# A change to a kernel

A Trainium2 kernel in raw Bass for eight cores. Each change is traced through the code before it is run; then its result is given, and at the end why.

## The inputs

From the reference program:

~~~python
D_MODEL = 1024
BATCH = 8
SEQ = 2048
DEPTH = 1
DEC_BATCH = 128
DEC_SEQ = 8
D_CONF = D_MODEL
CONF_K = 31
D_RNN = 5 * D_MODEL // 4
RNN_BLOCKS = 8
RNN_BLK = D_RNN // RNN_BLOCKS
RNN_K = 4
LRU_C = 8.0
D_FF = 3 * D_MODEL
FFN_K = 3
N_MOD = 6
EPS = 1e-6
IN_SPLITS = [D_CONF, 2 * D_CONF, 2 * D_CONF + D_RNN, 2 * D_CONF + 2 * D_RNN, 2 * D_CONF + 2 * D_RNN + D_MODEL]
D_IN = 2 * D_CONF + 2 * D_RNN + 2 * D_MODEL
def setup_inputs(seed: int = 0) -> dict:
    key = jax.random.key(seed)
    ks = jax.random.split(key, 40)
    f32 = jnp.float32
    nrm = lambda k, shape, scale: jax.random.normal(k, shape, f32) * scale
    L = DEPTH
    u_a = jax.random.uniform(ks[0], (L, D_RNN), f32, 0.9, 0.999)
    s = u_a ** (1.0 / LRU_C)
    lru_lambda = jnp.log(s / (1.0 - s))
    return {
        "x_prompt": nrm(ks[1], (BATCH, SEQ, D_MODEL), 1.0),
        "x_sample": nrm(ks[2], (DEC_BATCH, DEC_SEQ, D_MODEL), 1.0),
        "state_conf_conv": nrm(ks[3], (L, DEC_BATCH, CONF_K - 1, D_CONF), 0.5),
        "state_rnn_conv": nrm(ks[4], (L, DEC_BATCH, RNN_K - 1, D_RNN), 0.5),
        "state_rnn_h": nrm(ks[5], (L, DEC_BATCH, D_RNN), 0.5),
        "state_ffn_conv": nrm(ks[6], (L, DEC_BATCH, FFN_K - 1, 2 * D_FF), 0.5),
        "c_prompt": nrm(ks[7], (BATCH, D_MODEL), 1.0),
        "c_sample": nrm(ks[8], (DEC_BATCH, D_MODEL), 1.0),
        "w_ada": nrm(ks[9], (L, D_MODEL, N_MOD * D_MODEL), 0.5 * D_MODEL ** -0.5),
        "b_ada": nrm(ks[10], (L, N_MOD * D_MODEL), 0.02),
        "g_norm1": 1.0 + nrm(ks[11], (L, D_MODEL), 0.02),
        "w_in": nrm(ks[12], (L, D_MODEL, D_IN), D_MODEL ** -0.5),
        "w_conf_dw": nrm(ks[13], (L, CONF_K, D_CONF), CONF_K ** -0.5),
        "b_conf_dw": nrm(ks[14], (L, D_CONF), 0.02),
        "g_conf_ln": 1.0 + nrm(ks[15], (L, D_CONF), 0.02),
        "b_conf_ln": nrm(ks[16], (L, D_CONF), 0.02),
        "w_conf_out": nrm(ks[17], (L, D_CONF, D_MODEL), D_CONF ** -0.5),
        "w_rnn_conv": nrm(ks[18], (L, RNN_K, D_RNN), RNN_K ** -0.5),
        "b_rnn_conv": nrm(ks[19], (L, D_RNN), 0.02),
        "w_rg": nrm(ks[20], (L, RNN_BLOCKS, RNN_BLK, RNN_BLK), RNN_BLK ** -0.5),
        "b_rg": nrm(ks[21], (L, D_RNN), 0.02),
        "w_ig": nrm(ks[22], (L, RNN_BLOCKS, RNN_BLK, RNN_BLK), RNN_BLK ** -0.5),
        "b_ig": nrm(ks[23], (L, D_RNN), 0.02),
        "lru_lambda": lru_lambda,
        "w_rnn_out": nrm(ks[24], (L, D_RNN, D_MODEL), D_RNN ** -0.5),
        "w_out": nrm(ks[25], (L, D_MODEL, D_MODEL), D_MODEL ** -0.5),
        "g_norm2": 1.0 + nrm(ks[26], (L, D_MODEL), 0.02),
        "w_up": nrm(ks[27], (L, D_MODEL, 2 * D_FF), D_MODEL ** -0.5),
        "w_ffn_dw": nrm(ks[28], (L, FFN_K, 2 * D_FF), FFN_K ** -0.5),
        "b_ffn_dw": nrm(ks[29], (L, 2 * D_FF), 0.02),
        "w_down": nrm(ks[30], (L, D_FF, D_MODEL), D_FF ** -0.5),
        "g_final": 1.0 + nrm(ks[31], (D_MODEL,), 0.02),
    }
~~~

## The kernel

This version passes the check below. Parts that the changes do not touch are left out, as marked.

~~~python
import contextlib
import numpy as np
import concourse.bass as bass
import concourse.mybir as mybir
from concourse.bass_utils import run_bass_kernel_spmd
F32 = mybir.dt.float32
BF16 = mybir.dt.bfloat16
AF = mybir.ActivationFunctionType
ALU = mybir.AluOpType
NCORES = 8
D = 1024
T = 2048
NS = 16
TS = 8
DR = 1280
DFF = 3072
NPASS = 2
EPS = 1e-6
KC = 31
PVO = {}
_o = 0
for _n, _w in [("g1", 8), ("g2", 8), ("gf", 8), ("bcd", 8), ("gln", 8), ("bln", 8),
# ... lines 23 to 26 left out
NPV = _o
STO = {}
# ... lines 29 to 33 left out
NST = _o
def gate_klist():
    out = []
    for j in range(10):
        lo, hi = 128 * j, 128 * j + 127
        g_lo, g_hi = lo // 160, hi // 160
        k_lo, k_hi = (160 * g_lo) // 128, (160 * g_hi + 159) // 128
        out.append(list(range(k_lo, k_hi + 1)))
    return out
KLIST = gate_klist()
PW = (896, 1152)
W = (1024, 1152)
CBASE = (0, 1024)
NCMAX = 1152
class Tile:
    def __init__(self, t, c0, cn, ns):
        self.t, self.c0, self.cn, self.ns = t, c0, cn, ns
        self.pn = cn - ns
    def of(self, buf, ch):
        return buf[:, ch, self.c0:self.c0 + self.cn]
NB = (4 + 112 + NS * 5, 4 + 144)
NV = (128, 144)
NW = (192, 144)
LTILES = ((0, 512), (512, 512)), ((0, 432), (432, 432), (864, 288))
TILES = ([Tile(0, 0, 512, 0), Tile(1, 512, 512, 128)], [Tile(t, 384 * t, 384, 0) for t in range(3)])
def by_phase(ap, n):
    return ap.rearrange("p (q n) -> p n q", n=n)
def by_sample(ap):
    return ap.rearrange("p (s t) -> p s t", t=TS)
class Counts:
    def __init__(self, known=None):
        self.known = known
        self.n = {}
        self.at_ = {}
        self.sems = {}
    def up(self, sem, *key):
        self.n[sem] = self.n.get(sem, 0) + 1
        self.at_[key] = (sem, self.n[sem])
        return 1
    def landed(self, sem, *key):
        self.n[sem] = self.n.get(sem, 0) + 16
        self.at_[key] = (sem, self.n[sem])
        return 16
    def also(self, key, *other):
        self.at_[other] = self.at_[key]
    def at(self, *key):
        if self.known is None:
            return self.sems["none"], 0
        sem, v = self.known[key]
        return self.sems[sem], v
class Gate:
    def __init__(self, e):
        self.e = e
        self.met = {}
    def wait_ge(self, sem, v):
        if v > self.met.get(sem.name, 0):
            self.met[sem.name] = v
            self.e.wait_ge(sem, v)
class Step:
    def __init__(self, kind, p, i=0, t=0):
        self.kind, self.p, self.i, self.t = kind, p, i, t
        self.w, self.ps, self.tb, self.stt = [], {}, {}, []
NWB, PF = 11, 9
NRX = 7
GD = 8
class Plan:
    def __init__(self):
        self.steps = []
        self.slabs = []
        self.slab_of = {}
        self.last_use = {}
        self.npsum = 0
        self.ngt = 0
        self.nft = 0
        self.nht = 0
        self.nst = 0
        self.sq_user = None
        self.rstd = {}
        self.lnstt = {}
        self.bias_bank = self.npsum
        self.npsum += 1
        for t in range(2):
            self.step("xn", 0, 0, t)
        self.sq(0, 1, 0)
        self.stat(0, 1, 0)
        for k in range(4):
            self.ada(8 + k)
            self.ada(k)
            self.nrm(0, 1, 0, k)
        self.sq(0, 1, 1)
        self.stat(0, 1, 1)
        for k in range(4):
            self.nrm(0, 1, 1, k)
        for k in range(4, 8):
            self.ada(8 + k)
            self.ada(k)
            for t in range(2):
                self.nrm(0, 1, t, k)
        self.nrms(0, 1)
        self.step("states", 0)
        self.step("conf in", 0)
        for p in range(NPASS):
            self.mix(p)
            self.ffn(p)
    def step(self, kind, p, i=0, t=0):
        s = Step(kind, p, i, t)
        self.steps.append(s)
        return s
    def slab(self, s, key, kc=8):
        if key not in self.slab_of:
            self.slab_of[key] = len(self.slabs)
            self.slabs.append((key[1:], kc))
        s.w.append(self.slab_of[key])
        self.last_use[self.slab_of[key]] = s
    def bank(self, s, key, n=1):
        s.ps[key] = self.npsum
        self.npsum += n
    def gt(self, s, key=0):
        s.tb[key] = self.ngt
        self.ngt += 1
    def ft(self, s, key=0):
        s.tb[key] = self.nft
        self.nft += 1
    def ht(self, s):
        s.tb[0] = self.nht
        self.nht += 1
    def sq(self, p, w, t):
        s = self.step("sq", p, w, t)
        s.before = self.sq_user
        self.sq_user = ("stat", p, w, t)
    def stat(self, p, w, t):
        s = self.step("stat", p, w, t)
        self.bank(s, 0)
        s.stt = [self.nst]
        self.nst += 1
        self.rstd[p, w, t] = s.stt[0]
    def ada(self, fc):
        s = self.step("ada", 0, fc)
        self.slab(s, (0, "w_ada", fc))
        self.bank(s, 0)
    def nrm(self, p, w, t, ch):
        s = self.step("nrm", p, ch, t)
        s.which = w
        s.stt = [self.rstd[p, w, t]]
        self.gt(s)
    def nrms(self, p, w):
        s = self.step("nrms", p, 0, 1)
        s.which = w
        s.stt = [self.rstd[p, w, 1]]
    def fin(self, p, t):
        for ch in range(8):
            self.step("fin", p, ch, t).stt = [self.rstd[p, 3, t]]
        self.step("store", p, 0, t)
    def proj(self, kind, p, i, key, kc=8):
        s = self.step(kind, p, i)
        self.slab(s, (p,) + key, kc)
        self.bank(s, 0, len(TILES[p]))
        return s
    def rx(self, p, j):
        s = self.proj("rx", p, j, ("w_in", 16 + j))
        self.ht(s)
        self.step("conv4", p, j).tb = s.tb
    def glu(self, p, ch):
        s = self.step("glu", p, ch)
        for n, key in (("g", 8 + ch), ("v", ch)):
            self.slab(s, (p, "w_in", key))
            self.bank(s, n, len(TILES[p]))
        self.ht(s)
    def mx(self, p, ch):
        for half in range(2):
            self.step("mx", p, ch, half)
    def conv(self, p, ch):
        for half in range(2):
            self.bank(self.step("conv", p, ch, half), 0, 2)
    def bounce(self, p, u, v):
        s = self.step("bounce", p)
        s.u, s.v = u, v
    def mga(self, p, f):
        self.proj("mga", p, f, ("w_in", 36 + f))
    def rnn(self, p, j):
        self.proj("rg", p, j, ("w_in", 26 + j))
        s = self.step("gates", p, j)
        for n, w in (("r", "w_rg"), ("i", "w_ig")):
            self.slab(s, (p, w, j), 3)
            self.bank(s, n, len(TILES[p]))
        self.step("sqrt", p, j)
    def lnsq(self, p, t):
        s = self.step("lnsq", p, 0, t)
        s.before = self.sq_user
        self.sq_user = ("ln stat", p, t)
    def lnstat(self, p, t):
        s = self.step("lnstat", p, 0, t)
        self.bank(s, "s")
        self.bank(s, "q")
        s.stt = [self.nst, self.nst + 1]
        self.nst += 2
        self.lnstt[p, t] = s.stt
    def ln(self, p, t):
        for ch in range(8):
            s = self.step("ln", p, ch, t)
            s.stt = self.lnstt[p, t]
            self.gt(s)
    def mix(self, p):
        nt = len(TILES[p])
        self.nht = 0
        left = list(range(16, 40)) if p == 0 else []
        def adas(n):
            for _ in range(n):
                if left:
                    self.ada(left.pop(0))
        for j in range(NRX):
            self.rx(p, j)
            if p > 0 and j < len(TILES[p - 1]):
                self.stat(p - 1, 3, j)
                if j + 1 < len(TILES[p - 1]):
                    self.sq(p - 1, 3, j + 1)
                self.fin(p - 1, j)
            if j in (2, 4):
                ch = j // 2 - 1
                self.step("halo", p, ch)
                self.glu(p, ch)
                self.bounce(p, ch, None)
        self.mx(p, 0)
        for j in range(9):
            if j < 2:
                for ch in range(2 + 3 * j, 5 + 3 * j):
                    self.step("halo", p, ch)
            self.rnn(p, j)
            if j < 8:
                self.conv(p, j)
            if j < 7:
                self.mx(p, j + 1)
            self.step("scan", p, j)
            if j < 6:
                self.glu(p, j + 2)
            if j < 8:
                self.bounce(p, j + 2 if j < 6 else None, j)
            if 1 <= j <= 3:
                self.rx(p, j + 6)
            if j > 5:
                self.mga(p, j - 2)
            adas(3)
        self.lnsq(p, 0)
        self.rnn(p, 9)
        self.mga(p, 7)
        self.lnstat(p, 0)
        self.step("scan", p, 9)
        self.lnsq(p, 1)
        self.mga(p, 0)
        self.lnstat(p, 1)
        self.ln(p, 0)
        self.mga(p, 1)
        if nt == 3:
            self.lnsq(p, 2)
            self.lnstat(p, 2)
        self.ln(p, 1)
        self.mga(p, 2)
        self.mga(p, 3)
        if nt == 3:
            self.ln(p, 2)
        self.step("xload", p)
        for f in range(8):
            self.proj("co", p, f, ("w_co", f))
            s = self.step("yb", p, f)
            self.slab(s, (p, "w_ro", f, 0), 5)
            self.slab(s, (p, "w_ro", f, 1), 5)
            self.slab(s, (p, "w_in", 44 + f))
            self.bank(s, "m", nt)
            self.bank(s, "y", nt)
            for t in range(nt):
                self.gt(s, t)
        for t in range(nt):
            for f in range(8):
                s = self.step("out", p, f, t)
                self.slab(s, (p, "w_out", f))
                self.bank(s, 0)
                if f == 1 and t > 0:
                    self.stat(p, 2, t - 1)
                if f >= 2 and t > 0:
                    self.nrm(p, 2, t - 1, f - 2)
            if t > 0:
                for ch in (6, 7):
                    self.nrm(p, 2, t - 1, ch)
            self.sq(p, 2, t)
    def up(self, p, n, v, t=None):
        s = self.step("up", p, 24 * v + n, t)
        self.slab(s, (p, "w_up", 24 * v + n))
        self.bank(s, 0, len(TILES[p]) if t is None else 1)
        if not t:
            self.ft(s)
            self.first[24 * v + n] = s.tb
        s.tb = self.first[24 * v + n]
        s.sl = 2 * (n % 2) + v
    def taps(self, p, n, v):
        s = self.step("taps", p, 24 * v + n)
        s.tb = self.first[24 * v + n]
        s.sl = 2 * (n % 2) + v
    def mul(self, p, n):
        s = self.step("mul", p, n)
        s.tb = {"g": self.first[n][0], "v": self.first[24 + n][0]}
    def down(self, p, q, f, t=None):
        s = self.step("down", p, f, t)
        s.q = q
        self.slab(s, (p, "w_dn", q, f))
        self.bank(s, 0, len(TILES[p]) if t is None else 1)
    def ffn(self, p):
        nt = len(TILES[p])
        self.nft = 0
        self.first = {}
        for t in range(nt):
            for n in (0, 1):
                for v in (0, 1):
                    self.up(p, n, v, t)
            if t == 0:
                self.stat(p, 2, nt - 1)
                if p == 0:
                    self.nrms(p, 2)
                for ch in range(8):
                    self.nrm(p, 2, nt - 1, ch)
        self.taps(p, 0, 0)
        self.taps(p, 0, 1)
        self.taps(p, 1, 0)
        self.mul(p, 0)
        self.taps(p, 1, 1)
        left = list(range(40, 48)) if p == 0 else []
        for n in range(2, 24):
            self.up(p, n, 0)
            self.taps(p, n, 0)
            self.mul(p, n - 1)
            self.up(p, n, 1)
            self.taps(p, n, 1)
            if left:
                self.ada(left.pop(0))
            if n >= 9:
                self.down(p, (n - 9) // 8, (n - 9) % 8)
            if p + 1 < NPASS and n == 17:
                self.step("xn", p + 1, 0, 0)
            if p + 1 < NPASS and n == 22:
                self.sq(p + 1, 1, 0)
            if p + 1 < NPASS and n == 23:
                self.stat(p + 1, 1, 0)
        self.mul(p, 23)
        self.down(p, 1, 7)
        if p + 1 < NPASS:
# ... lines 378 to 380 left out
            for ch in range(8):
                self.nrm(p + 1, 1, 0, ch)
            for f in range(8):
                self.down(p, 2, f)
                if f >= 4 and f - 3 < nn:
                    self.sq(p + 1, 1, f - 3)
                if f >= 5 and f - 4 < nn:
                    self.stat(p + 1, 1, f - 4)
                    for ch in range(8):
                        self.nrm(p + 1, 1, f - 4, ch)
            self.sq(p, 3, 0)
        else:
            for t in range(nt):
                for f in range(8):
                    self.down(p, 2, f, t)
                    if f == 1 and t > 0:
                        self.stat(p, 3, t - 1)
                        self.fin(p, t - 1)
# ... lines 399 to 402 left out
    def __init__(self, ps, c0, cn, t, sh, s=False):
        self.ps, self.c0, self.cn, self.t, self.sh, self.s = ps, c0, cn, t, sh, s
    def of(self, buf):
        return self.sh(buf[:, self.c0:self.c0 + self.cn])
def build_program(nc, dram, known):
    plan = Plan()
    C = Counts(known)
    top = [16640]
    def alloc(name, shape, dt, at=None):
        nb = int(np.prod(shape[1:])) * (4 if dt == F32 else 2)
        nb = (nb + 63) // 64 * 64
        if at is None:
            at = top[0]
            top[0] += nb
        assert at + nb <= 229376, (name, at + nb)
        ends[name] = at + nb
        return nc.alloc_sbuf_tensor_at(name, list(shape), dt, offset=at).ap()
    ends = {}
    PV = alloc("PV", [128, NPV], F32)
    CNEG = alloc("CNEG", [128, 20], F32)
    HB = alloc("HB", [128, 20], F32)
    HBA = alloc("HBA", [128, 8], F32)
    MSKF = alloc("MSKF", [128, 128], F32)
    CTs = alloc("CTs", [128, 8, 17], F32)
    MSK = alloc("MSK", [128, 128], BF16)
    BH = alloc("BH", [128, 16], BF16)
    BD = alloc("BD", [128, 8], F32)
    BM = alloc("BM", [128, 1], F32)
    ONES = alloc("ONES", [128, 128], BF16)
    CTb = alloc("CTb", [128, 8, 17], BF16)
    MOD = alloc("MOD", [128, 48, 17], F32)
    ST = alloc("ST", [128, NST], F32)
    CSN = alloc("CSN", [128, 8, NS * TS], BF16)
    UH = alloc("UH", [128, 8, 32], BF16)
    WT = alloc("WT", [128, 64, 40], BF16)
    RXH = alloc("RXH", [128, 10, 3], BF16)
    UPH = alloc("UPH", [128, 48, 2], BF16)
    HCAR = alloc("HCAR", [128, 10], F32)
    FX = alloc("FX", [128, 16], F32)
    FG = alloc("FG", [128, NS * TS], F32)
    EPSB = alloc("EPSB", [128, 1], F32)
    H = alloc("H", [128, 8, NCMAX], BF16)
    WB = alloc("WB", [128, NWB, 8 * 128], BF16)
    vat = top[0]
    STAT = [alloc("STAT%d" % i, [128, 512], F32) for i in range(4)]
    V8 = [alloc("V8%d" % i, [128, 8, 144], BF16, at=vat + 2304 * i) for i in range(3)]
    gat = top[0]
    GT = [alloc("GT%d" % i, [128, 512], F32) for i in range(4)]
    uat = top[0]
    SQ = alloc("SQ", [128, 8, 512], BF16)
    xat = top[0]
    X = alloc("X", [128, 8, NCMAX], F32)
    yat = top[0]
    YA = alloc("YA", [128, 8, NCMAX], BF16)
    rat = top[0]
    top[0] = xat
    BT = [[alloc("B%s%d" % (n, i), [128, NCMAX], F32) for n in ("R", "I", "A")] for i in range(2)]
    MX = [alloc("MX0", [128, 20, 128], BF16), alloc("MX1", [128, 20, 128], BF16, at=gat)]
# ... lines 461 to 463 left out
    FT = [alloc("FT%d" % i, [128, NCMAX], F32) for i in range(4)]
    top[0] = rat
    UC = alloc("UC", [128, 8, 8 * NB[0]], BF16)
    RX = alloc("RX", [128, NRX, 3 + PW[1]], BF16)
    hat = top[0]
    HG = alloc("HG", [128, 10, NCMAX], BF16)
    CSB = alloc("CSB", [128, 8, NS * 32], BF16, at=hat + 6 * 2 * NCMAX)
    top[0] = rat
    GV = alloc("GV", [128, 24, NCMAX], BF16)
    UPB = alloc("UPB", [128, 4, 2 + PW[1]], BF16)
    FS = alloc("FS", [128, 8, NS * TS], F32, at=rat + 20 * 2 * NCMAX)
    XN = [[alloc("XN00", [128, 8, 512], F32, at=yat), alloc("XN01", [128, 8, 512], F32, at=rat)],
          [alloc("XN10", [128, 8, 384], F32, at=rat), alloc("XN11", [128, 8, 384], F32, at=rat + 12288),
           alloc("XN12", [128, 8, 384], F32, at=yat)]]
    PS = nc.alloc_psum_tensor("psb", [128, 8 * 512], F32).ap()
    def pv(name, i, w=1):
        o = PVO[name] + i
        return PV[:, o:o + w]
    def st(name):
        o, w = STO[name]
        return ST[:, o:o + w]
    def ps1(n, cn):
        return PS[:, (n % 8) * 512:(n % 8) * 512 + cn]
# ... lines 487 to 505 left out
    def cut(p, part):
        if p > 0 or part.c0 + part.cn <= PW[0]:
            return [part]
        n = PW[0] - part.c0
        return [Part(part.ps[:, 0:n], part.c0, n, part.t, same),
                Part(by_sample(part.ps[:, n:n + NS * TS]), PW[0], NS * TS, part.t, by_sample, True)]
    def parts(p, n0):
        return [c for r in runs(p, n0) for c in cut(p, r)]
    def flat(p):
        a = [Part(None, 0, PW[p], len(TILES[p]) - 1, same)]
        if p == 0:
            a.append(Part(None, PW[0], NS * TS, 1, by_sample, True))
        return a
    def one(p, t, n):
        tl = TILES[p][t]
        return Part(ps1(n, tl.cn), tl.c0, tl.cn, t, same)
    def windows(buf2, h, part, j):
        if part.s:
            o = h + PW[0]
            return buf2[:, o:o + NS * (h + TS)].rearrange("p (s w) -> p s w", w=h + TS)[:, :, j:j + TS]
        return part.sh(buf2[:, part.c0 + j:part.c0 + j + part.cn])
    def hist_s(buf2, h, j, n):
        o = h + PW[0]
        return buf2[:, o:o + NS * (h + TS)].rearrange("p (s w) -> p s w", w=h + TS)[:, :, j:j + n]
    def old(p, ch):
        return UC[:, ch, 0:8 * NB[p]].rearrange("p (q n) -> p q n", n=NB[p])[:, :, 0:4]
    def final(p, ch):
        n = PW[p] // 8
        return UC[:, ch, 0:8 * NB[p]].rearrange("p (q n) -> p q n", n=NB[p])[:, :, n:n + 4]
    def samples(ch):
        return UC[:, ch, 0:8 * NB[0]].rearrange("p (q n) -> p q n", n=NB[0])[:, :, 116:196].rearrange("p q (s w) -> p q s w", w=5)
    def mod_s(sec, ch):
        return MOD[:, sec * 8 + ch, 0:16].unsqueeze(2).to_broadcast([128, NS, TS])
    def mod_p(sec, ch):
        return MOD[:, sec * 8 + ch, 16:17]
    def wsrc(m):
        key, kc = plan.slabs[m]
        return dram[key[0]][key[1]] if len(key) == 2 else dram[key[0]][key[1], key[2]]
    def wb(m):
        return WB[:, m % NWB, :].rearrange("p (k f) -> p k f", f=128)
    SEMS = ["none", "consts", "fs_in", "rs_in", "h_in", "cs_in", "wt_in", "cs_old", "cs_new", "st_out", "x_in", "xn_in0", "xn_in1", "xn_in2",
# ... lines 547 to 553 left out
    def pe_program(e):
        g = Gate(e)
        def bank(n):
            if n >= 8:
                g.wait_ge(*C.at("bank free", n - 8))
        def proj(s, sem, name, unit, ks, rhs, ready, ts=None):
            p = s.p
            n = unit
            for tl in (TILES[p] if ts is None else ts):
                bank(n)
                for x, (m, k) in enumerate(ks):
                    g.wait_ge(*C.at("slab in", m))
                    ready(x, tl)
                    mm = e.matmul(ps1(n, tl.cn), lhsT=wb(m)[:, k, :], rhs=rhs(x, tl), start=x == 0, stop=x == len(ks) - 1)
                mm.then_inc(C.sems[sem], C.up(sem, name, p, s.i, tl.t))
                n += 1
            for m, k in ks:
                if plan.last_use[m] is s:
                    C.also((name, p, s.i, tl.t), "slab", m)
        def k8(m):
            return [(m, k) for k in range(8)]
        def h_ready(p, which):
            def ready(k, tl):
                g.wait_ge(*C.at("H", p, which, k, tl.t))
                if tl.ns:
                    g.wait_ge(*C.at("H s", p, which))
            return ready
# ... lines 581 to 587 left out
        for s in plan.steps:
# ... lines 589 to 597 left out
            elif kind == "ada":
# ... lines 599 to 606 left out
                C.also(("ada", i), "slab", m)
            elif kind == "rx":
                proj(s, "pe_rnn", "rx", s.ps[0], k8(s.w[0]), h_of, h_ready(p, 1))
            elif kind == "rg":
                proj(s, "pe_rnn", "rg", s.ps[0], k8(s.w[0]), h_of, h_ready(p, 1))
            elif kind == "gates":
                kl = KLIST[i]
                for m, n in zip(s.w, ("r", "i")):
                    proj(s, "pe_rnn", "gate " + n, s.ps[n], [(m, k) for k in range(len(kl))],
                         lambda x, tl: tl.of(RX, kl[x] % NRX),
                         lambda x, tl: g.wait_ge(*C.at("xr", p, kl[x])))
            elif kind == "glu":
                proj(s, "pe_conf", "glu g", s.ps["g"], k8(s.w[0]), h_of, h_ready(p, 1))
                proj(s, "pe_conf", "glu v", s.ps["v"], k8(s.w[1]), h_of, h_ready(p, 1))
            elif kind == "conv":
                h = s.t
# ... lines 623 to 662 left out
    def act_program(e):
        g = Gate(e)
        def ft(p, n):
            if n >= 4:
                g.wait_ge(*C.at("FT read", p, n - 4))
            return FT[n % 4]
        def ht(p, n):
            if n >= 2:
                g.wait_ge(*C.at("HT read", p, n - 2))
            return FT[n % 2]
        def free(s, key, p, name, t=None):
            for x in range(len(TILES[p]) if t is None else 1):
                C.also(name, "bank free", s.ps[key] + x)
# ... lines 676 to 683 left out
        for s in plan.steps:
            p, i, kind = s.p, s.i, s.kind
            if kind == "sq":
# ... lines 687 to 689 left out
                for ch in range(8):
                    if i == 1:
                        g.wait_ge(*C.at("XN", p, s.t))
                        src = XN[p][s.t][:, ch, :]
                    else:
                        g.wait_ge(*C.at("X" if i == 2 else "X3", p, ch, s.t))
                        src = tl.of(X, ch)
                    e.activation(out=SQ[:, ch, 0:tl.cn], in_=src, func=AF.Square).then_inc(C.sems["act_norm"], C.up("act_norm", "SQ", p, i, s.t, ch))
            elif kind == "stat":
# ... lines 699 to 708 left out
                e.activation(out=rs, in_=rs, func=AF.Exp, scale=-0.5).then_inc(C.sems["act_norm"], C.up("act_norm", "rstd", n))
            elif kind == "nrm":
                tl = TILES[p][s.t]
                n = s.tb[0]
# ... lines 713 to 717 left out
            elif kind == "ada":
# ... lines 719 to 726 left out
                C.also(("bank free", s.ps[0]), "mod", i)
            elif kind == "rx":
                j = i % NRX
                for t in range(len(TILES[p])):
                    g.wait_ge(*C.at("nrm read", p, t))
                f = ht(p, s.tb[0])
                if i >= NRX:
                    g.wait_ge(*C.at("gate i", p, i - NRX + 1, len(TILES[p]) - 1))
                    g.wait_ge(*C.at("bx", p, i - NRX))
                for c in parts(p, s.ps[0]):
                    g.wait_ge(*C.at("rx", p, i, c.t))
                    e.activation(out=windows(RX[:, j, :], 3, c, 3), in_=c.ps, func=AF.Copy).then_inc(C.sems["act_rnn"], C.up("act_rnn", "RX", p, i))
                    e.activation(out=c.of(f), in_=c.ps, func=AF.Identity, bias=pv("brc", i), scale=pv("wrc", i * 4 + 3)).then_inc(
                        C.sems["act_rnn"], C.up("act_rnn", "tap3", p, i))
                free(s, 0, p, ("tap3", p, i))
            elif kind == "rg":
                if p == 0 and i >= 6:
                    g.wait_ge(*C.at("CSB read"))
                for c in runs(p, s.ps[0]):
# ... lines 746 to 748 left out
            elif kind == "gates":
                TR, TI, TA = BT[i % 2]
# ... lines 751 to 769 left out
            elif kind == "sqrt":
                TR = BT[i % 2][0]
                g.wait_ge(*C.at("a2", p, i))
                e.activation(out=TR[:, 0:W[p]], in_=TR[:, 0:W[p]], func=AF.Sqrt, bias=0.25, scale=-0.25).then_inc(
                    C.sems["act_rnn"], C.up("act_rnn", "mult", p, i))
            elif kind == "glu":
                f = ht(p, s.tb[0])
                for c in runs(p, s.ps["g"]):
                    g.wait_ge(*C.at("glu g", p, i, c.t))
                    e.activation(out=c.of(f), in_=c.ps, func=AF.Tanh, scale=0.5).then_inc(C.sems["act_conf"], C.up("act_conf", "glu tanh", p, i))
                free(s, "g", p, ("glu tanh", p, i))
            elif kind == "conv":
                h = s.t
# ... lines 783 to 865 left out
    def dve_program(e):
        g = Gate(e)
        def gt(n):
            if n >= 4:
                g.wait_ge(*C.at("GT read", n - 4))
            return GT[n % 4]
# ... lines 872 to 913 left out
        for s in plan.steps:
            p, i, kind = s.p, s.i, s.kind
            if kind == "ada" and i // 8 in (1, 4):
                g.wait_ge(*C.at("mod", i))
                e.tensor_scalar(out=MOD[:, i, :], in0=MOD[:, i, :], scalar1=1.0, scalar2=pv("g1" if i // 8 == 1 else "g2", i % 8), op0=ALU.add, op1=ALU.mult).then_inc(
                    C.sems["dve_mod"], C.up("dve_mod", "mod scale", i))
            elif kind == "nrm":
                tl = TILES[p][s.t]
                sc, sh = (1, 0) if s.which == 1 else (4, 3)
                n = s.stt[0]
                tb = gt(s.tb[0])
                rs = STAT[n % 4]
                src = XN[p][s.t][:, i, :] if s.which == 1 else tl.of(X, i)
                g.wait_ge(*C.at("rstd", n))
                g.wait_ge(*C.at("mod scale", sc * 8 + i))
                if s.which == 1 and p > 0:
                    g.wait_ge(*C.at("up", p - 1, 47, len(TILES[p - 1]) - 1))
                if s.which == 2:
                    g.wait_ge(*C.at("mgb", p, 7, len(TILES[p]) - 1))
                e.scalar_tensor_tensor(out=tb[:, 0:tl.pn], in0=src[:, 0:tl.pn], scalar=mod_p(sc, i), in1=rs[:, 0:tl.pn], op0=ALU.mult, op1=ALU.mult).then_inc(
                    C.sems["dve_norm"], C.up("dve_norm", "scaled", p, s.which, i, s.t))
                if i == 7 and not tl.ns:
                    C.also(("scaled", p, s.which, i, s.t), "STAT read", n)
                    if s.which == 1:
                        C.also(("scaled", p, s.which, i, s.t), "nrm read", p, s.t)
            elif kind == "nrms":
                tl = TILES[p][1]
                sc, sh = (1, 0) if s.which == 1 else (4, 3)
                n = s.stt[0]
                o = tl.pn
                src = XN[p][1][:, :, o:tl.cn] if s.which == 1 else X[:, :, tl.c0 + o:tl.c0 + tl.cn]
                g.wait_ge(*C.at("rstd", n))
                if s.which == 2:
# ... lines 947 to 961 left out
                if s.which == 1:
                    C.also(("H s", p, s.which), "nrm read", p, 1)
            elif kind == "conv4":
                f = FT[s.tb[0] % 2]
                j = i % NRX
                g.wait_ge(*C.at("RX halo", p, i))
                g.wait_ge(*C.at("tap3", p, i))
                for c in flat(p):
# ... lines 970 to 979 left out
                C.also(("tap", p, i, c.s, 0), "xr", p, i)
            elif kind == "glu":
                f = FT[s.tb[0] % 2]
                for c in parts(p, s.ps["v"]):
                    g.wait_ge(*C.at("glu v", p, i, c.t))
                    g.wait_ge(*C.at("glu tanh", p, i))
                    e.scalar_tensor_tensor(out=c.of(f), in0=c.of(f), scalar=1.0, in1=c.ps, op0=ALU.add, op1=ALU.mult).then_inc(
                        C.sems["dve_conf"], C.up("dve_conf", "glu", p, i))
                for x in range(len(TILES[p])):
                    C.also(("glu", p, i), "bank free", s.ps["v"] + x)
            elif kind == "mx":
                h = s.t
# ... lines 992 to 1004 left out
            elif kind == "scan":
                TR, TI, TA = BT[i % 2]
                w = W[p]
                xr = RX[:, i % NRX, 0:w]
                g.wait_ge(*C.at("mult", p, i))
                e.scalar_tensor_tensor(out=TI[:, 0:w], in0=TI[:, 0:w], scalar=1.0, in1=TR[:, 0:w], op0=ALU.add, op1=ALU.mult).then_inc(
# ... lines 1011 to 1093 left out
            elif kind == "taps":
                f = FT[s.tb[0] % 4]
                g.wait_ge(*C.at("UPB halo", p, i))
                g.wait_ge(*C.at("tap2", p, i))
                for c in flat(p):
# ... lines 1099 to 1123 left out
    def pool_program(e):
        g = Gate(e)
        sent = [0]
        def loads(s):
            for m0 in s.w:
                while sent[0] < min(len(plan.slabs), m0 + PF):
                    m = sent[0]
                    sent[0] += 1
                    kc = plan.slabs[m][1]
                    if m >= NWB:
                        g.wait_ge(*C.at("slab", m - NWB))
                    e.dma_start(out=WB[:, m % NWB, 0:kc * 128], in_=wsrc(m)).then_inc(
                        C.sems["w_in%d" % (m % NWB)], C.landed("w_in%d" % (m % NWB), "slab in", m))
# ... lines 1137 to 1141 left out
        for s in plan.steps:
# ... lines 1143 to 1145 left out
            if kind == "conf in":
                e.dma_start(out=CSB, in_=dram["cs_in"]).then_inc(C.sems["cs_in"], C.landed("cs_in", "CSB"))
                e.dma_start(out=WT, in_=dram["wt"]).then_inc(C.sems["wt_in"], C.landed("wt_in", "WT"))
            elif kind == "halo":
                if p == 0:
                    g.wait_ge(*C.at("nrm read", 0, 1))
                    g.wait_ge(*C.at("CSB"))
                    e.memset(old(0, i), 0.0).then_inc(C.sems["pool_conf"], C.up("pool_conf", "UC zero", i))
                    e.tensor_scalar(out=samples(i)[:, :, :, 0:4], in0=CSB[:, i, :].rearrange("p (q s w) -> p q s w", s=NS, w=4), scalar1=2.0, scalar2=None,
                                    op0=ALU.mult).then_inc(C.sems["pool_conf"], C.up("pool_conf", "UC halo", p, i))
                    C.also(("UC halo", p, i), "CSB read")
                else:
                    g.wait_ge(*C.at("down2", p - 1, 7, len(TILES[p - 1]) - 1))
                    for t in range(len(TILES[p])):
                        g.wait_ge(*C.at("nrm read", p, t))
                    g.wait_ge(*C.at("conf saved", p - 1, i))
                    e.tensor_copy(out=old(p, i), in_=UH[:, i, :].rearrange("p (q n) -> p q n", n=4)).then_inc(C.sems["pool_conf"], C.up("pool_conf", "UC halo", p, i))
            elif kind == "bounce" and s.u is not None:
                i = s.u
                g.wait_ge(*C.at("UC", p, i))
# ... lines 1166 to 1170 left out
                else:
                    o, _ = STO["conf_p"]
                    e.tensor_scalar(out=ST[:, o + i * 32:o + (i + 1) * 32].rearrange("p (q n) -> p q n", n=4), in0=final(p, i), scalar1=0.5, scalar2=None,
                                    op0=ALU.mult).then_inc(C.sems["pool_conf"], C.up("pool_conf", "conf saved", p, i))
                if p == 0 and i == 7:
                    g.wait_ge(*C.at("conf new", 7))
                    e.dma_start(out=dram["cs_new"], in_=CSN).then_inc(C.sems["cs_new"], C.landed("cs_new", "cs new"))
            elif kind == "glu":
                f = FT[s.tb[0] % 2]
                g.wait_ge(*C.at("glu", p, i))
                for c in flat(p):
                    fb = f[:, c.c0:c.c0 + c.cn].rearrange("p (n q) -> p n q", q=8)
# ... lines 1183 to 1188 left out
                C.also(("UC", p, i), "HT read", p, s.tb[0])
            elif kind == "rx":
                j = i % NRX
                for t in range(len(TILES[p])):
                    g.wait_ge(*C.at("nrm read", p, t))
                if i >= NRX:
                    g.wait_ge(*C.at("gate i", p, i - NRX + 1, len(TILES[p]) - 1))
                    g.wait_ge(*C.at("bx", p, i - NRX))
                    g.wait_ge(*C.at("RX saved", p, i - NRX))
                if p == 0:
                    g.wait_ge(*C.at("rs in"))
                    o, _ = STO["rconv_s"]
                    iv = ST[:, o + i * 48:o + (i + 1) * 48].rearrange("p (s w) -> p s w", w=3)
                    e.memset(RX[:, j, 0:3], 0.0).then_inc(C.sems["pool_rnn"], C.up("pool_rnn", "RX zero", i))
                    e.tensor_copy(out=hist_s(RX[:, j, :], 3, 0, 3), in_=iv).then_inc(C.sems["pool_rnn"], C.up("pool_rnn", "RX halo", p, i))
                else:
                    g.wait_ge(*C.at("down2", p - 1, 7, len(TILES[p - 1]) - 1))
                    g.wait_ge(*C.at("RX saved", p - 1, i))
                    e.tensor_copy(out=RX[:, j, 0:3], in_=RXH[:, i, :]).then_inc(C.sems["pool_rnn"], C.up("pool_rnn", "RX halo", p, i))
            elif kind == "conv4":
                j = i % NRX
                g.wait_ge(*C.at("RX", p, i))
                if p == 0:
                    g.wait_ge(*C.at("RX halo", p, i))
                    o, _ = STO["rconv_s"]
                    dv = ST[:, o + i * 48:o + (i + 1) * 48].rearrange("p (s w) -> p s w", w=3)
                    e.tensor_copy(out=dv, in_=hist_s(RX[:, j, :], 3, 8, 3)).then_inc(C.sems["pool_rnn"], C.up("pool_rnn", "RX saved s", p, i))
                if not last:
                    e.tensor_copy(out=RXH[:, i, :], in_=RX[:, j, PW[p]:PW[p] + 3]).then_inc(C.sems["pool_rnn"], C.up("pool_rnn", "RX saved", p, i))
                else:
                    o, _ = STO["rconv_p"]
                    e.tensor_copy(out=ST[:, o + i * 3:o + (i + 1) * 3], in_=RX[:, j, PW[p]:PW[p] + 3]).then_inc(C.sems["pool_rnn"], C.up("pool_rnn", "RX saved", p, i))
            elif kind == "up" and not s.t:
                n = i % 24
                o, _ = STO["ffn_s"]
                if n == 0:
                    g.wait_ge(*C.at("yb", p, 7, len(TILES[p]) - 1))
                    g.wait_ge(*C.at("RX saved", p, 9))
                else:
                    if n >= 2:
                        g.wait_ge(*C.at("tapped", p, i - 2))
                        g.wait_ge(*C.at("UPB saved", p, i - 2))
                if p == 0:
                    g.wait_ge(*C.at("fs in"))
                    e.memset(UPB[:, s.sl, 0:2], 0.0).then_inc(C.sems["pool_ffn"], C.up("pool_ffn", "UPB zero", i))
                    iv = ST[:, o + i * 32:o + (i + 1) * 32].rearrange("p (s w) -> p s w", w=2)
                    e.tensor_copy(out=hist_s(UPB[:, s.sl, :], 2, 0, 2), in_=iv).then_inc(C.sems["pool_ffn"], C.up("pool_ffn", "UPB halo", p, i))
                else:
                    g.wait_ge(*C.at("UPB saved", p - 1, i))
                    e.tensor_copy(out=UPB[:, s.sl, 0:2], in_=UPH[:, i, :]).then_inc(C.sems["pool_ffn"], C.up("pool_ffn", "UPB halo", p, i))
            elif kind == "taps":
                o, _ = STO["ffn_s"]
                g.wait_ge(*C.at("UPB", p, i))
                if p == 0:
                    g.wait_ge(*C.at("UPB halo", p, i))
                    dv = ST[:, o + i * 32:o + (i + 1) * 32].rearrange("p (s w) -> p s w", w=2)
                    e.tensor_copy(out=dv, in_=hist_s(UPB[:, s.sl, :], 2, 8, 2)).then_inc(C.sems["pool_ffn"], C.up("pool_ffn", "UPB saved s", p, i))
                if not last:
                    e.tensor_copy(out=UPH[:, i, :], in_=UPB[:, s.sl, PW[p]:PW[p] + 2]).then_inc(C.sems["pool_ffn"], C.up("pool_ffn", "UPB saved", p, i))
                else:
                    o2, _ = STO["ffn_p"]
                    e.tensor_copy(out=ST[:, o2 + i * 2:o2 + (i + 1) * 2], in_=UPB[:, s.sl, PW[p]:PW[p] + 2]).then_inc(C.sems["pool_ffn"], C.up("pool_ffn", "UPB saved", p, i))
        for j in range(10):
            g.wait_ge(*C.at("h_s", j))
            g.wait_ge(*C.at("h_p", j))
            g.wait_ge(*C.at("RX saved", NPASS - 1, j))
            g.wait_ge(*C.at("RX saved s", 0, j))
        for ch in range(8):
            g.wait_ge(*C.at("conf saved", NPASS - 1, ch))
        for c in range(48):
            g.wait_ge(*C.at("UPB saved", NPASS - 1, c))
            g.wait_ge(*C.at("UPB saved s", 0, c))
        e.dma_start(out=dram["st"], in_=ST).then_inc(C.sems["st_out"], C.landed("st_out", "st out"))
        g.wait_ge(*C.at("cs new"))
        g.wait_ge(*C.at("st out"))
    def sp_program(e):
        g = Gate(e)
        for s in plan.steps:
            p, i, kind = s.p, s.i, s.kind
            if kind == "xn":
                tl = TILES[p][s.t]
                if p > 0 and s.t == 0:
                    g.wait_ge(*C.at("down0", p - 1, 7, len(TILES[p - 1]) - 1))
                if p > 0 and s.t == 1:
                    g.wait_ge(*C.at("GV", p - 1, 23))
                    g.wait_ge(*C.at("down1", p - 1, 7, len(TILES[p - 1]) - 1))
                if p == 0 and s.t == 1:
                    g.wait_ge(*C.at("XN", 0, 0))
                c0 = CBASE[p] + tl.c0
                e.dma_start(out=XN[p][s.t], in_=dram["xT"][:, :, c0:c0 + tl.cn]).then_inc(
                    C.sems["xn_in%d" % s.t], C.landed("xn_in%d" % s.t, "XN", p, s.t))
            elif kind == "states":
                g.wait_ge(*C.at("ada", 7))
                for name, key in (("rs_in", "rconv_s"), ("h_in", "h_s"), ("fs_in", "ffn_s")):
                    e.dma_start(out=st(key), in_=dram[name]).then_inc(C.sems[name], C.landed(name, name[:-3] + " in"))
                e.dma_start(out=dram["cs_old"], in_=dram["cs_in"]).then_inc(C.sems["cs_old"], C.landed("cs_old", "cs old"))
            elif kind == "bounce":
                nb, nv = NB[p], NV[p]
                if s.u is not None:
                    g.wait_ge(*C.at("UC", p, s.u))
                    g.wait_ge(*C.at("UC halo", p, s.u))
                    e.dma_start(out=dram["u%d" % p][s.u].rearrange("g (c q) n -> (g c) (q n)", q=8), in_=UC[:, s.u, 0:8 * nb]).then_inc(
                        C.sems["u_out"], C.landed("u_out", "U out", p, s.u))
                if s.v is not None:
                    g.wait_ge(*C.at("V8", p, s.v, 1))
                    e.dma_start(out=dram["v%d" % p][s.v].rearrange("g c n -> c g n"), in_=V8[s.v % 3][:, :, 0:nv]).then_inc(
                        C.sems["v_out"], C.landed("v_out", "V out", p, s.v))
                if s.u is not None:
                    if s.u >= 3:
                        g.wait_ge(*C.at("conv", p, s.u - 3, 1))
                    else:
                        g.wait_ge(*C.at("stat", 0, 1, 1) if p == 0 else C.at("stat", p - 1, 3, len(TILES[p - 1]) - 1))
                        if p > 0:
                            for t in range(len(TILES[p - 1])):
                                g.wait_ge(*C.at("y out", p - 1, t))
                    g.wait_ge(*C.at("U out", p, s.u))
                    e.dma_start(out=U8[s.u % 3][:, :, 0:nb], in_=dram["u%d" % p][s.u].rearrange("g c n -> c g n")).then_inc(
                        C.sems["u_in"], C.landed("u_in", "U8", p, s.u))
                if s.v is not None:
                    g.wait_ge(*C.at("conf saved", p, s.v))
                    g.wait_ge(*C.at("V out", p, s.v))
                    e.dma_start(out=UC[:, s.v, 0:8 * nv], in_=dram["v%d" % p][s.v].rearrange("g (c q) n -> (g c) (q n)", q=8)).then_inc(
                        C.sems["v_in"], C.landed("v_in", "VC", p, s.v))
            elif kind == "xload":
                g.wait_ge(*C.at("HG", p, 9))
                g.wait_ge(*C.at("conv", p, 7, 1))
                e.dma_start(out=X[:, :, 0:W[p]], in_=dram["xT"][:, :, CBASE[p]:CBASE[p] + W[p]]).then_inc(C.sems["x_in"], C.landed("x_in", "X in", p))
            elif kind == "store":
                tl = TILES[p][s.t]
                c0 = CBASE[p] + tl.c0
                g.wait_ge(*C.at("y", p, 7, s.t))
                e.dma_start(out=dram["yT"][:, :, c0:c0 + tl.cn], in_=X[:, :, tl.c0:tl.c0 + tl.cn]).then_inc(
                    C.sems["y_out%d" % s.t], C.landed("y_out%d" % s.t, "y out", p, s.t))
        for t in range(3):
            g.wait_ge(*C.at("y out", NPASS - 1, t))
        g.wait_ge(*C.at("cs old"))
    with contextlib.ExitStack() as stack:
        for name in SEMS:
            C.sems[name] = stack.enter_context(nc.semaphore(name))
        with nc.Block() as block:
            @block.tensor
            def _(e):
                pe_program(e)
            @block.scalar
            def _(e):
                act_program(e)
            @block.vector
            def _(e):
                dve_program(e)
            @block.gpsimd
            def _(e):
                pool_program(e)
            @block.sync
            def _(e):
                sp_program(e)
    return C.at_
def make_nc():
    nc = bass.Bass("TRN2", target_bir_lowering=False)
    dram = {}
    def din(name, shape):
        dram[name] = nc.dram_tensor(name, list(shape), F32, kind="ExternalInput").ap()
    din("xT", [128, 8, T + NS * TS])
    din("cT", [128, 8, 17])
    din("cs_in", [128, 8, NS * 32])
    din("wt", [128, 64, 40])
    din("rs_in", [128, 10 * NS * 3])
    din("h_in", [128, 10 * NS])
    din("fs_in", [128, 48 * NS * 2])
# ... lines 1357 to 1367 left out
    dram["yT"] = nc.dram_tensor("yT", [128, 8, T + NS * TS], F32, kind="ExternalOutput").ap()
    dram["st"] = nc.dram_tensor("st", [128, NST], F32, kind="ExternalOutput").ap()
    for i in range(NPASS):
        dram["u%d" % i] = nc.dram_tensor("u%d" % i, [8, 8, 128, NB[i]], BF16).ap()
        dram["v%d" % i] = nc.dram_tensor("v%d" % i, [8, 8, 128, NV[i]], BF16).ap()
    dram["cs_old"] = nc.dram_tensor("cs_old", [128, 8, NS * 32], F32, kind="ExternalOutput").ap()
    dram["cs_new"] = nc.dram_tensor("cs_new", [128, 8, NS * TS], F32, kind="ExternalOutput").ap()
    return nc, dram
_CACHE = {}
def get_nc():
    if "nc" not in _CACHE:
        nc, dram = make_nc()
        known = build_program(nc, dram, None)
        nc, dram = make_nc()
        build_program(nc, dram, known)
        _CACHE["nc"] = nc
    return _CACHE["nc"]
def fm(a, nch):
    a = np.asarray(a)
    lead = a.shape[:-1]
    a = a.reshape(lead + (nch, 128))
    nd = a.ndim
    perm = (nd - 1, nd - 2) + tuple(range(nd - 2))
    return np.ascontiguousarray(a.transpose(perm))
def slab(w, kc):
    K, Fd = w.shape
    a = w.reshape(kc, 128, Fd // 128, 128).transpose(2, 1, 0, 3)
    return np.ascontiguousarray(a).reshape(Fd // 128, 128, kc * 128)
def kernel(x_prompt, x_sample, state_conf_conv, state_rnn_conv, state_rnn_h, state_ffn_conv,
# ... lines 1397 to 1400 left out
    A = lambda v: np.asarray(v, dtype=f32)
    x_prompt, x_sample = A(x_prompt), A(x_sample)
    pvv = np.zeros((128, NPV), f32)
    def put(name, arr):
        w = arr.reshape(128, -1).shape[1]
        pvv[:, PVO[name]:PVO[name] + w] = arr.reshape(128, -1)
# ... lines 1407 to 1430 left out
    def gate_slab(wg):
        full = np.zeros((DR, DR), f32)
        for g in range(8):
            full[g * 160:(g + 1) * 160, g * 160:(g + 1) * 160] = wg[g]
        out = np.zeros((10, 128, 3, 128), f32)
        for j in range(10):
            for t, k in enumerate(KLIST[j]):
                out[j, :, t, :] = full[k * 128:(k + 1) * 128, j * 128:(j + 1) * 128]
        return out.reshape(10, 128, 3 * 128)
# ... lines 1440 to 1469 left out
    def unfm(a):
        nd = a.ndim
        perm = tuple(range(2, nd)) + (1, 0)
        b = a.transpose(perm)
        return b.reshape(b.shape[:-2] + (b.shape[-2] * 128,))
# ... lines 1475 to 1494 left out
~~~

## The check

Each version is built for the chip and then run in the instruction-level simulator with its race detector on. The run must end, and the outputs must be finite and agree with the reference within bounds. A version can fail by a data race, a semaphore race, a deadlock, NaN or inf, wrong values, a read of memory that it has not written, or a refusal by the build. The simulator fills memory that was never written with NaN and refuses most reads of bytes that still belong to an earlier tile.

## Change 1, to the kernel above

~~~diff
--- before.py
+++ after.py
@@ -116,19 +116,18 @@
             self.step("xn", 0, 0, t)
         self.sq(0, 1, 0)
         self.stat(0, 1, 0)
-        for k in range(4):
+        for k in range(6):
             self.ada(8 + k)
             self.ada(k)
             self.nrm(0, 1, 0, k)
         self.sq(0, 1, 1)
         self.stat(0, 1, 1)
-        for k in range(4):
-            self.nrm(0, 1, 1, k)
-        for k in range(4, 8):
+        for k in range(6, 8):
             self.ada(8 + k)
             self.ada(k)
-            for t in range(2):
-                self.nrm(0, 1, t, k)
+            self.nrm(0, 1, 0, k)
+        for k in range(8):
+            self.nrm(0, 1, 1, k)
         self.nrms(0, 1)
         self.step("states", 0)
         self.step("conf in", 0)
@@ -241,23 +240,21 @@
             for _ in range(n):
                 if left:
                     self.ada(left.pop(0))
-        for j in range(NRX):
+        for j in range(3):
             self.rx(p, j)
             if p > 0 and j < len(TILES[p - 1]):
                 self.stat(p - 1, 3, j)
                 if j + 1 < len(TILES[p - 1]):
                     self.sq(p - 1, 3, j + 1)
                 self.fin(p - 1, j)
-            if j in (2, 4):
-                ch = j // 2 - 1
-                self.step("halo", p, ch)
-                self.glu(p, ch)
-                self.bounce(p, ch, None)
+            if j < 2:
+                self.step("halo", p, j)
+                self.glu(p, j)
+                self.bounce(p, j, None)
         self.mx(p, 0)
         for j in range(9):
-            if j < 2:
-                for ch in range(2 + 3 * j, 5 + 3 * j):
-                    self.step("halo", p, ch)
+            if j < 6:
+                self.step("halo", p, j + 2)
             self.rnn(p, j)
             if j < 8:
                 self.conv(p, j)
@@ -268,11 +265,11 @@
                 self.glu(p, j + 2)
             if j < 8:
                 self.bounce(p, j + 2 if j < 6 else None, j)
-            if 1 <= j <= 3:
-                self.rx(p, j + 6)
+            if j < 7:
+                self.rx(p, j + 3)
             if j > 5:
                 self.mga(p, j - 2)
-            adas(3)
+            adas(1)
         self.lnsq(p, 0)
         self.rnn(p, 9)
         self.mga(p, 7)
@@ -293,6 +290,7 @@
             self.ln(p, 2)
         self.step("xload", p)
         for f in range(8):
+            adas(2)
             self.proj("co", p, f, ("w_co", f))
             s = self.step("yb", p, f)
             self.slab(s, (p, "w_ro", f, 0), 5)
@@ -1272,8 +1270,6 @@
                 if p > 0 and s.t == 1:
                     g.wait_ge(*C.at("GV", p - 1, 23))
                     g.wait_ge(*C.at("down1", p - 1, 7, len(TILES[p - 1]) - 1))
-                if p == 0 and s.t == 1:
-                    g.wait_ge(*C.at("XN", 0, 0))
                 c0 = CBASE[p] + tl.c0
                 e.dma_start(out=XN[p][s.t], in_=dram["xT"][:, :, c0:c0 + tl.cn]).then_inc(
                     C.sems["xn_in%d" % s.t], C.landed("xn_in%d" % s.t, "XN", p, s.t))
~~~

### Trace

1. The diff, in order.
   - Plan init: the `ada`/`nrm` opening is reordered. Tile 0 norms now run with k = 0..7, and tile 1 norms follow in one block. It touches MOD, GT slots, STAT, SQ, H and PSUM bank numbers.
   - `mix`, first loop: `range(NRX)` becomes `range(3)`. Halo, glu and bounce of channels 0 and 1 move from j = 2, 4 to j = 0, 1. It touches RX, HT, UC, U8, the u DRAM buffers and `y_out*`.
   - `mix`, main loop: one halo per trip (j+2), touching UC and CSB.
   - `rx(p, j + 3)` for j < 7 replaces `rx(p, j + 6)` for j = 1..3, touching RX slots and HT.
   - `adas(3)` becomes `adas(1)`, and `adas(2)` is added before each `co`. These touch MOD, WB slabs and banks.
   - `sp_program`: the wait on XN 0,0 before the second xn load is removed.

2. Plan init. Does a tile 1 `nrm` now come before its statistic? The order is `sq(0,1,0)`, `stat`, six trips of ada(8+k), ada(k), nrm tile 0; then `sq(0,1,1)`, `stat`, k = 6, 7; then eight tile 1 norms. The nrm code waits `C.at("rstd", n)` and `C.at("mod scale", sc * 8 + i)`, and both come from earlier steps. For tile 0, i = 7 is still the last norm, so `"STAT read"` and `"nrm read"` mark a true end. For tile 1, `nrms` follows at the end as before. GT numbering follows the new step order through `self.ngt`. Closed.

3. ada counts. `left` is 16..39, 24 entries. Nine trips of one take 16..24, and co f = 0..6 take two each, 25..38. At f = 7 the last, 39, goes. Sections 3 and 4 (24..39) are first read by `nrm(p, 2, ...)` inside the out loop, after f = 7. Section 2 (16..23) is emptied by j = 7. No entry is left over, and the slab numbers are dealt in step order, so the ring keeps its order.

4. The rx spread. Do the gates at rnn j find every xr chunk? KLIST: 0:[0,1], 1:[0,1,2], 2:[1,2,3], 3:[2,3,4], 4:[3,4], 5:[5,6], 6:[5,6,7], 7:[6,7,8], 8:[7,8,9], 9:[8,9]. Before rnn(j) the rx steps issued reach min(j+2, 9). The highest chunks needed are 1, 2, 3, 4, 4, 6, 7, 8, 9, 9, all at most j+2 (rnn 5 needs 6, has 7; rnn 7 needs 8, has 9). No gate waits on a later rx.

5. RX slot reuse. rx 7 (slot 0) now comes at j = 4 and waits `gate i` of chunk 1 and `bx` of chunk 0. Chunk 0 is read by gates 0 and 1 only. rx 8 (slot 1) waits gate 2; chunk 1 is read by gates 0..2. rx 9 (slot 2) waits gate 3; chunk 2 is read by gates 1..3. All those gates precede the steps in plan order, and Pool also waits `RX saved`. Closed on both engines.

6. Halos. At p = 0, halo i reads CSB and the also-line remakes `"CSB read"`, so its final meaning is halo 7, now at j = 5. The Activation engine waits it at `p == 0 and i >= 6`, in rnn(6), at j = 6. CSB starts at HG chunk 6, so chunks 0..5 do not touch it. Halo 7 stands earlier in Pool's stream than j = 6, and its own waits are on `nrm read` and `CSB`. No cycle arises. Each halo still comes before its channel's glu.

7. The removed XN wait. The two loads write XN00 at `yat` and XN01 at `rat`, and count on `xn_in0` and `xn_in1`. With separate semaphores, completions cannot be confused; the Trainium skill's page "DMA: Bandwidth & Descriptors" warns only where two DMAs in flight share one. At p = 0 XN10..12 are not live. Disjoint and closed.

8. The moved bounce, pass 0, u = 0. SP waits `UC`, `UC halo`, sends U out, then waits `C.at("stat", 0, 1, 1) if p == 0`, which is the initial tile 1 stat, done long before. Nothing from SP's own later code is needed. Fine for pass 0; u = 1 is alike.

9. The moved bounce, pass 1. Does SP's wait list name something SP has not yet issued? For p = 1 the steps by j are:
   - j = 0: rx 0; `stat(0,3,0)`; `sq(0,3,1)`; `fin(0,0)`, ending in `step("store", 0, 0, 0)`; halo 0; glu 0; `bounce(1, 0, None)`.
   - j = 1: rx 1; `stat(0,3,1)`; `fin(0,1)`, ending in `store` for tile 1; halo 1; glu 1; `bounce(1, 1, None)`.
   
   For u = 0 < 3, SP runs
   `g.wait_ge(*C.at("stat", 0, 1, 1) if p == 0 else C.at("stat", p - 1, 3, len(TILES[p - 1]) - 1))`
   and then
   `for t in range(len(TILES[p - 1])): g.wait_ge(*C.at("y out", p - 1, t))`.
   TILES[0] has two tiles, so it waits ("y out", 0, 0) and ("y out", 0, 1).

10. Who raises ("y out", 0, 1)? Only SP's `store` branch: `C.sems["y_out%d" % s.t], C.landed("y_out%d" % s.t, "y out", p, s.t)`. For tile 1 this is the first increment on `y_out1`, so the known value is 16. That DMA belongs to `fin(0,1)` at j = 1, after the bounce in SP's single instruction stream. SP stops at `y_out1 >= 16` with the semaphore at 0, and the instruction that would raise it stands behind the wait. Could `Gate.met` skip the wait? It skips only values SP already waited for on that semaphore; none on `y_out1` came earlier. Could the two-pass build give 0? The zero value comes only when `known is None`; the second build uses the final key table, 16.

11. Was that order safe before? There the first bounce came at j = 2, after `fin(0,0)` and `fin(0,1)`; with two tiles both stores preceded it. In the new text the j = 0 bounce jumps ahead of the tile 1 store. The other wait, stat(0,3,1), hangs on PE's step at j = 1 and can be met without SP, so the y out wait is what closes the cycle. Without SP, U8 for channel 0 never arrives, so conv of pass 1 and everything after it waits too.

12. Weighing. Steps 2 to 8 show no unordered access in pass 0, though `runs`, parts of `pe_program` and other left-out lines were not seen. Step 10 is certain on every schedule: SP waits for its own later DMA at the start of pass 1. The forecast is a deadlock on the Sync queue, at the U8 load of channel 0 in pass 1.

Verdict before the run: it deadlocks (chance of passing: 2 in 100).

### Result

The version deadlocked.

~~~text
DeadlockException: Deadlock detected!
simulate(): machine quiescent with 5 timeline(s) still parked — deadlock:
  Core 0: SP waits for an instruction of its own.
  Core 0: SP is stuck at I-15039 (EventSemaphore, just before kernel.py:1301): y_out1 (Sem115) is 0 and must be >= 16. SP I-15043 (DMACopy, kernel.py:1316) would add 16, but comes 4 instructions after this wait, on the same engine; 1 more instruction would add to it.
  Core 0: DVE is stuck at I-12364 (EventSemaphore, just before kernel.py:999): y_out1 (Sem115) is 0 and must be >= 16. SP I-15043 (DMACopy, kernel.py:1316) would add 16, but comes 4 instructions after I-15039, where SP is stuck; 1 more instruction would add to it.
  Core 0: PE is stuck at I-4364 (EventSemaphore, just before kernel.py:628): u_in (Sem151) is 128 and must be >= 144. SP I-15041 (DMACopy, kernel.py:1301) would add 16, but comes 2 instructions after I-15039, where SP is stuck; 7 more instructions would add to it.
  Core 0: ACT is stuck at I-10067 (EventSemaphore, just before kernel.py:759): y_out1 (Sem115) is 0 and must be >= 16. SP I-15043 (DMACopy, kernel.py:1316) would add 16, but comes 4 instructions after I-15039, where SP is stuck; 1 more instruction would add to it.
  Core 0: PL is stuck at I-14327 (EventSemaphore, just before kernel.py:1186): dve_conf (Sem138) is 36 and must be >= 41. DVE I-12365 (TensorTensor, kernel.py:999) would add 1, but comes 1 instruction after I-12364, where DVE is stuck; 22 more instructions would add to it.
~~~

## Trying a fix

Steps 9 to 11 found it: SP's I-15039 (kernel.py:1301) is the pass 1, channel 0 bounce waiting for `y_out1 >= 16`, and I-15043 is the tile 1 store behind it. In pass 1 both bounces must follow `fin(0, 1)`; halos, glus and pass 0 may stay.

~~~diff
--- before.py
+++ after.py
@@ -251,5 +251,6 @@
                 self.step("halo", p, j)
                 self.glu(p, j)
-                self.bounce(p, j, None)
+                for ch in ([j] if p == 0 else range(2 * j)):
+                    self.bounce(p, ch, None)
         self.mx(p, 0)
         for j in range(9):
~~~

In pass 1 the trip j = 0 now emits no bounce, and j = 1 emits both after the two stores, so SP issues each `y out` before waiting for it. Neither store needs U8. Pool's save of channel 0 moves behind glu 1, which fills another UC channel. Bank, slab and HT numbers do not change. The remaining risk is a race in pass 1 that rests on the left-out lines of `mx`, `conv` or `gates`. Chance of passing: 85 in 100.

The patched version passed the check.

The run confirms that no deadlock remains in the simulator; the patched version was not run on a chip. The patch cures the fault: SP issues both stores before the first bounce of pass 1. It gives up channel 0's early bounce in that pass, so its U write follows tile 1's store and Pool's save follows glu 1. By the printed order, channel 0's bounce placed straight after `fin(0, 1)`, ahead of halo 1, would also clear the deadlock; that order was not run.

## Why change 1 failed

The rule is that a wait must not stand ahead of an increment that it needs when both are in one instruction stream and no other stream can make that increment. It applies to SP's bounce branch, which in pass 1, for `s.u` below 3, waits for every store of the pass before. Until the change, the first bounce at j = 2 protected these lines.

A chip would hang too (not run): the skill's hang page names unsatisfiable semaphore waits as a cause.

The trace in hindsight. The forecast was right, and step 10 decided it.

In step 6, "Each halo still comes before its channel's glu" holds in plan order, channel j+2's halo preceding `glu(p, j + 2)`.

Recounted and correct: 24 entries in `left`, 9 taken by `adas(1)` and 15 by `adas(2)`; the highest gate chunks against min(j+2, 9); two earlier stores in the old order.

The failing run ends in pass 1, so it does not settle steps 4 and 5 there. The patched version passed with those hunks unchanged, which settles them for the simulator, though no run tested either hunk alone.

To carry over. When a step is moved earlier in a plan that every engine walks in order, list the waits that each engine's branch makes for it, and check, separately for each pass, that none needs, directly or through another engine's wait, an increment the same engine issues only later in its own stream.
